# A change to a kernel

A Trainium2 kernel in Tile. Each change is traced through the code before it is run; then its result is given, and at the end why.

## The inputs

From the reference program:

~~~python
D_MODEL = 1024
BATCH = 1
SEQ = 1024
DEPTH = 2
N_MIXERS = 4
N_PER_MIXER = tuple((DEPTH - m + N_MIXERS - 1) // N_MIXERS for m in range(N_MIXERS))
PLE_DIM = 256
ROPE_THETA = 10000.0
EPS = 1e-6
Q_BLOCK = 128
D_FF = (-((-8 * D_MODEL) // 3) + 255) // 256 * 256
GLA_HEADS = 4
GLA_DK = D_MODEL // 2
GLA_DV = D_MODEL
GLA_HK = GLA_DK // GLA_HEADS
GLA_HV = GLA_DV // GLA_HEADS
GLA_RANK = 16
GLA_TAU = 16.0
GLA_CHUNK = 64
GLA_IN = 2 * GLA_DK + 2 * GLA_DV + 2 * GLA_RANK
DIFF_HEAD_DIM = 64
DIFF_HEADS = D_MODEL // (2 * DIFF_HEAD_DIM)
DIFF_IN = 3 * D_MODEL
SSD_D_INNER = 2 * D_MODEL
SSD_HEAD_DIM = 64
SSD_HEADS = SSD_D_INNER // SSD_HEAD_DIM
SSD_GROUPS = 8
SSD_STATE = 128
SSD_CONV = 5
SSD_CHUNK = 128
SSD_CONV_DIM = SSD_D_INNER + 2 * SSD_GROUPS * SSD_STATE
SSD_IN = SSD_D_INNER + SSD_CONV_DIM + 2 * SSD_HEADS
DIL_PAIRS = ((128, 1), (512, 4), (2048, 16))
DIL_GROUPS = len(DIL_PAIRS)
DIL_HEADS = 16
DIL_HEAD_DIM = 64
DIL_IN = 3 * DIL_GROUPS * DIL_WIDTH
~~~

The reference program's inputs, by name, type and shape:

~~~text
x: float32 [1, 1024, 1024]
p: float32 [2, 1, 1024, 256]
norm_mix: float32 [2, 1024]
norm_ffn: float32 [2, 1024]
ffn_w_in: float32 [2, 1024, 5632]
ffn_w_out: float32 [2, 2816, 1024]
ple_norm: float32 [2, 1024]
ple_w_gate: float32 [2, 1024, 1024]
ple_w_proj: float32 [2, 256, 1024]
gla_w_in: float32 [1, 1024, 3104]
gla_w_gate_f: float32 [1, 16, 512]
gla_b_gate_f: float32 [1, 512]
gla_w_gate_b: float32 [1, 16, 512]
gla_b_gate_b: float32 [1, 512]
gla_g_out: float32 [1, 256]
gla_w_out: float32 [1, 1024, 1024]
diff_w_in: float32 [1, 1024, 3072]
diff_g_q: float32 [1, 2, 64]
diff_g_k: float32 [1, 2, 64]
diff_lam_q1: float32 [1, 64]
diff_lam_k1: float32 [1, 64]
diff_lam_q2: float32 [1, 64]
diff_lam_k2: float32 [1, 64]
diff_g_sub: float32 [1, 128]
diff_w_out: float32 [1, 1024, 1024]
ssd_w_in: float32 [0, 1024, 6208]
ssd_conv_w: float32 [0, 5, 4096]
ssd_conv_b: float32 [0, 4096]
ssd_dt_bias_f: float32 [0, 32]
ssd_a_log_f: float32 [0, 32]
ssd_dt_bias_b: float32 [0, 32]
ssd_a_log_b: float32 [0, 32]
ssd_d: float32 [0, 32]
ssd_g_norm: float32 [0, 2048]
ssd_w_out: float32 [0, 2048, 1024]
dil_w_in: float32 [0, 1024, 9216]
dil_g_q: float32 [0, 3, 64]
dil_g_k: float32 [0, 3, 64]
dil_w_out: float32 [0, 1024, 1024]
~~~

## The kernel

This version passes the check below. Parts that the changes do not touch are left out, as marked.

~~~python
import itertools
import math
from contextlib import ExitStack
import concourse.bass as bass
import concourse.tile as tile
from concourse import mybir
from concourse._compat import with_exitstack
F32 = mybir.dt.float32
F32R = mybir.dt.float32r
U32 = mybir.dt.uint32
AF = mybir.ActivationFunctionType
ALU = mybir.AluOpType
AX = mybir.AxisListType
PSUM = bass.MemoryType.PSUM
DRAM = bass.MemoryType.DRAM
P = 128
S = 1024
D = 1024
KT = D // P
NT = S // P
DFF = 2816
NJ = DFF // P
NG = NJ // 2
EPS = 1e-6
GH = 4
GDV = 256
CH = 64
NC = S // CH
TAU = 16.0
Q_SCALE = 128 ** -0.5
PACE, PACE_END = 0.67, 0.72
DH = 8
LAMBDA_INIT = 0.8 - 0.6 * math.exp(-0.3)
# ... lines 34 to 40 stand in the diff
"""
def f32(ap):
    return ap.bitcast(F32)
def sl(i, n=P):
    return slice(i * n, (i + 1) * n)
def both(pair, *idx):
    return pair[0][idx], pair[1][idx]
@with_exitstack
def kernel_body(
    ctx: ExitStack,
    tc: tile.TileContext,
    x, p, norm_mix, norm_ffn, ffn_w_in, ffn_w_out, ple_norm, ple_w_gate, ple_w_proj,
    gla_w_in, gla_w_gate_f, gla_b_gate_f, gla_w_gate_b, gla_b_gate_b, gla_g_out, gla_w_out,
    diff_w_in, diff_g_q, diff_g_k, diff_lam_q1, diff_lam_k1, diff_lam_q2, diff_lam_k2,
    diff_g_sub, diff_w_out,
    c_ident, c_mask, c_rope,
    out,
    dbg=None,
):
    nc = tc.nc
    x = x[0]
    out = out[0]
    const = ctx.enter_context(tc.tile_pool(name="const", bufs=1))
    praw = ctx.enter_context(tc.tile_pool(name="praw", bufs=4))
    pw = ctx.enter_context(tc.tile_pool(name="pw", bufs=6))
    ph = ctx.enter_context(tc.tile_pool(name="ph", bufs=8))
    tiny = ctx.enter_context(tc.tile_pool(name="tiny", bufs=4))
    psA = ctx.enter_context(tc.tile_pool(name="psA", bufs=2, space=PSUM))
    psB = ctx.enter_context(tc.tile_pool(name="psB", bufs=4, space=PSUM))
    dram = ctx.enter_context(tc.tile_pool(name="dram", bufs=1, space=DRAM))
    mhalf = const.tile([P, 8], F32, name="mhalf")
    bg = const.tile([P, 2, GH], F32, name="bg")
    rs = const.tile([P, GH, NT], F32, name="rs")
    ls = const.tile([P, 2], F32, name="ls")
    neglam = const.tile([P, 1], F32, name="neglam")
    const.tile([P, 24], F32, name="pad0")
    tiny.tile([P, 8], F32, tag="pad", name="pad1")
    ident = const.tile([P, P], F32, name="ident")
    nc.sync.dma_start(ident, c_ident)
    identr = const.tile([P, P], F32R, name="identr")
    nc.vector.tensor_copy(identr, ident)
    nc.vector.memset(mhalf, -0.5)
    def ptA(name):
        return psA.tile([P, 2, 512], F32, tag="A", name=name)
    def ptB(name):
        return psB.tile([P, 512], F32, tag="B", name=name)
    def ht(name, shape=None):
        return ph.tile([P] + (shape or [D]), F32, tag="h", name=name)
    def rawt(name, shape=None):
        return praw.tile([P] + (shape or [D]), F32, tag="raw", name=name)
    def open_pool(name, side="left"):
        return tc.alloc_tile_pool(name=name, bufs=1, side=side, reuse_waits="tile")
    def hi_lo(src, hi, lo, lo_eng=None):
        nc.scalar.copy(hi, src)
        (lo_eng or nc.vector).tensor_tensor(lo, src, f32(hi), ALU.subtract)
    def load_w(src, shape, name, pair=None, lo_eng=None):
        raw = rawt(name + "_raw", shape)
        nc.sync.dma_start(raw, src)
        pair = pair or tuple(pw.tile([P] + shape, F32R, tag="w", name=f"{name}{i}") for i in range(2))
        hi_lo(raw, pair[0], pair[1], lo_eng or nc.gpsimd)
        return pair
    def w_cols(w, k0, nk, c0, ncol):
        return w[k0 * P:(k0 + nk) * P, c0:c0 + ncol].rearrange("(k p) f -> p k f", p=P)
    def load_cols(w, k0, nk, c0, ncol, name):
        return load_w(w_cols(w, k0, nk, c0, ncol), [nk, ncol], name)
    def block_t(pool, name, bufs=2):
        return pool.tile([P, 4, D], F32R, tag="x", name=name, bufs=bufs)
    def load_wout(w, pools, bufs, name, engs, lead=1):
        wo, raw = [], {}
        for k in range(-1, KT):
            for i in range(0 if k < 0 else k + lead, min(k + lead + 1, KT)):
                raw[i] = rawt(f"{name}{i}_raw")
                nc.sync.dma_start(raw[i], w[sl(i), :])
            if k >= 0:
                if k % 4 == 0:
                    blk = [block_t(pools[k // 4], f"{name}{k}{z}", bufs) for z in range(2)]
                wo.append(both(blk, ALL, k % 4))
                hi_lo(raw.pop(k), *wo[k], engs[k % len(engs)])
            yield wo
    def mm3(ps, lhs, rhs, start, stop, **kw):
# ... lines 121 to 124 left out
    def rstd_of(ss, n, scale, name):
        r = tiny.tile([P, n], F32, tag=f"rstd{n}", name=name)
        nc.gpsimd.tensor_scalar(r, ss, scale, EPS, ALU.mult, ALU.add)
# ... lines 128 to 170 left out
    def gla(hx, hx_pool, gain):
# ... lines 172 to 201 left out
        class W:
            def __init__(self, c0, ncol, name, pool=pw, tag="w", src=w_in, kt=KT):
                self.c0, self.ncol, self.name, self.pool, self.tag, self.src, self.kt = c0, ncol, name, pool, tag, src, kt
                self.nk = min(KT, 1024 // ncol)
                self.raw, self.pair = {}, {}
            def load(self, parts=None):
                for i in parts or self.parts():
                    self.raw[i] = rawt(f"{self.name}_raw{i}", [self.nk, self.ncol])
                    nc.sync.dma_start(self.raw[i], w_cols(self.src, i * self.nk, self.nk, self.c0, self.ncol))
            def split(self, i, eng=nc.gpsimd):
                raw = self.raw.pop(i)
                pools = [(self.pool, self.tag), (self.pool, self.tag) if self.kt == KT else (ph, "h")]
                pair = tuple(z.tile([P, self.nk, self.ncol], F32R, tag=tag, name=f"{self.name}_{i}{j}")
# ... lines 215 to 217 left out
                for c in range(2):
                    eng.tensor_tensor(*(z[:, sl(c, self.nk * self.ncol // 2)] for z in flat), ALU.subtract)
# ... lines 220 to 224 left out
        def trans_proj(w, dst, key, nm):
            t = ht(nm + "T", [2, 512])
# ... lines 227 to 281 left out
        def v_out(h):
            def emit(t, ps):
                v = pool.tile([P, 2, GDV], F32, tag="v", name=f"v{h}_{t}", bufs=7)
# ... lines 285 to 287 left out
        def r_out(h):
            def emit(t, ps):
                r = pool.tile([P, 2, GDV], F32, tag="r", name=f"r{h}_{t}", bufs=2)
# ... lines 291 to 293 left out
        def jobs(names):
            offs = {"q": (0, P), "k": (512, P), "v": (1024, GDV), "r": (2048, GDV)}
            ws = [W(offs[n][0] + h * offs[n][1], offs[n][1], f"w{n}{h}") if n != "p" else
                  W(0, D, "wp0", src=ple_w_proj[0], kt=2) for n, h in names]
# ... lines 298 to 302 left out
            for j, (n, h) in enumerate(names):
# ... lines 304 to 307 left out
                elif n == "p":
# ... lines 309 to 333 left out
            st["end"] = True
        st = {}
# ... lines 336 to 338 left out
        def ga(h, d, half):
            st["gt", h, d, half] = tmp = rawt(f"gt{h}{d}{half}", [2, 512])
            nc.scalar.activation(tmp[:, 0, :], st["gp", h, d, half], AF.Abs, bias=bg[:, d, h:h + 1])
        def gn(h, d, half):
            nc.vector.tensor_scalar(st["gt", h, d, half][:, 1, :], st.pop(("gp", h, d, half)), bg[:, d, h:h + 1], 0.0,
                                    ALU.add, ALU.min)
        def gx(h, d, half):
            tmp = st["gt", h, d, half]
            nc.scalar.activation(tmp[:, 0, :], tmp[:, 0, :], AF.Exp, scale=-1.0)
        def gl(h, d):
            for half in range(2):
                tmp = st["gt", h, d, half]
                nc.scalar.activation(tmp[:, 0, :], tmp[:, 0, :], AF.Ln, bias=1.0)
        def gs(h, d, half, eng=nc.gpsimd):
            tmp = st["gt", h, d, half]
            eng.tensor_tensor(tmp[:, 1, :], tmp[:, 1, :], tmp[:, 0, :], ALU.subtract)
        def gc(h, d, half):
            if (h, d) not in gate:
                gate[h, d] = (ht(f"B{h}_{d}"), pool.tile([P, 4, NT], F32, tag="mid", name=f"mid{h}_{d}", bufs=4))
            Bh, la = gate[h, d][0][:, sl(half, 512)], st.pop(("gt", h, d, half))[:, 1, :]
            f = slice(None, None, 1 - 2 * d)
            nc.vector.tensor_tensor_scan(Bh[:, f], gcon["reset"], la[:, f], 0.0, ALU.mult, ALU.add)
        def gd(h, d):
# ... lines 362 to 364 left out
            mid, end = one(CH - 1 + d), one(P - 1 if d == 0 else 0)
            nc.gpsimd.tensor_scalar(m[:, 0, :], mid, 1.0 / TAU, None, ALU.mult)
            nc.gpsimd.tensor_scalar(m[:, 1, :], mid, -1.0 / TAU, None, ALU.mult)
            nc.gpsimd.tensor_tensor(m[:, 2, :], end, mid, ALU.subtract)
            a, nxt = (slice(0, NT - 1), slice(1, NT))[::1 - 2 * d]
            nc.gpsimd.tensor_tensor(m[:, 2, a], m[:, 2, a], mid[:, nxt], ALU.add)
# ... lines 371 to 441 left out
        def w(x):
# ... lines 443 to 448 left out
            else:
                y = prev(x)
                nc.vector.scalar_tensor_tensor(w_, st["w", y], alpha(y), ps, ALU.mult, ALU.add)
# ... lines 452 to 471 left out
        def oad(x):
            h, d, t = x
            if d == 0:
# ... lines 475 to 478 left out
                else:
                    nc.vector.tensor_tensor(o, ob[:, t, :], ps, ALU.add)
# ... lines 481 to 484 left out
        def og(x):
            h, d, t = x
            if d == 0:
# ... lines 488 to 491 left out
                if t == NT - 1 or h == GH - 1:
                    nc.gpsimd.tensor_scalar(rs[:, h, c], rs[:, h, c], 1.0 / GDV, EPS, ALU.mult, ALU.add)
                    nc.gpsimd.tensor_tensor(rs[:, h, c], rs[:, h, c], mhalf[:, c], op=ALU.pow)
        core = {"e0": lambda x: e(x, 0), "e1": lambda x: e(x, 1), "q": q, "k": k, "hi": hi, "lo": lo, "kup": kup, "kuh": kuh,
                "kul": kul, "vvh": vvh, "vvl": vvl, "sp": sp, "sev": sev, "cp": cp, "ph": ph_, "pl": pl, "up": up, "w": w,
# ... lines 497 to 502 left out
        def split_z():
            wz["pair"] = pair = tuple(pw.tile([P, KT, P], F32R, tag="w", name=f"wz{i}") for i in range(2))
# ... lines 505 to 511 left out
        wv = W(1024, GDV, "wv0", ph, "h")
# ... lines 513 to 515 left out
        def LX(t):
            xs[t] = ht(f"x{t}")
            nc.sync.dma_start(xs[t], x[sl(t), :])
        def GL():
# ... lines 520 to 544 left out
        def QK(n, half):
# ... lines 546 to 549 left out
            if half == 0:
                t = ht(n + "0T", [2, 512])
# ... lines 552 to 568 left out
        order = [
# ... lines 570 to 573 left out
            ("gc00", -12), ("sh", -2), ("oad", -2), ("gc01", -14), ("F", 0), ("gm00", -7), ("ph", -1),
# ... lines 575 to 579 left out
        go, hs, done, wo = {}, [], [], []
        def gate_l(t):
            new = ht if t < 2 else rawt
# ... lines 583 to 592 left out
        tiles = out_tiles(hs, x, wo, gate_l, gate_c, "go")
        calls, tick, LO, LEAD = 0, 0, len(steps), 7
        def core_step(s):
            nonlocal calls, tick
            for name, off in order:
# ... lines 598 to 608 left out
                elif name == "W":
# ... lines 610 to 612 left out
                elif name[0] == "g":
# ... lines 614 to 616 left out
                elif 0 <= i < len(steps):
                    core[name](steps[i])
        start_ops = {
            "LX": LX, "GL": GL, "SQ": SQ, "MU": MU, "TR": TR, "VM": VM, "ZM": ZM,
            "wvL": lambda i: wv.load((i,)), "wqL": wq.load, "wkL": wk.load, "zL": load_z, "wgL": load_gates, "CL": load_consts,
            "wvS": lambda i: wv.split(i), "wvV": lambda i: wv.split(i, nc.vector), "wqS": lambda: wq.split(0),
            "wkS": lambda: wk.split(0), "wqV": lambda: wq.split(0, nc.vector), "wkV": lambda: wk.split(0, nc.vector),
            "zS": split_z, "wgS": split_gates,
# ... lines 625 to 635 left out
                core_step(s)
        pool.release()
        return hs, itertools.chain(done, tiles)
    mid = {}
    def out_tiles(hs, h_dram, wo, load, comp, nm):
        src, pair = {}, {}
        for i in range(NT + 2):
            if i == 0:
                load(0)
            if i + 1 < NT:
                load(i + 1)
            if i < NT:
                hs.append(ht(f"{nm}h{i}"))
                nc.sync.dma_start(hs[i], h_dram[sl(i), :])
            if 1 <= i <= NT:
                pair[i - 1] = tuple(pw.tile([P, KT, P], F32R, tag="w", name=f"{nm}t{i}{j}") for j in range(2))
                transpose_t(src.pop(i - 1), pair[i - 1][0], pair[i - 1][1], f"{nm}t{i - 1}")
            if i < NT:
                src[i] = comp(i)
            if i >= 2:
                t = i - 2
                if (t, -1) in mid:
                    mid[t, -1]()
                for n in range(2):
                    ps = ptA(f"{nm}{t}{n}")[:, 0, :]
                    for k in range(KT):
                        mm3(ps, both(pair[t], ALL, k), both(wo[k], ALL, sl(n, 512)), k == 0, k == KT - 1)
                        if k % 2:
                            yield None
                    nc.vector.tensor_tensor(hs[t][:, sl(n, 512)], hs[t][:, sl(n, 512)], ps, ALU.add)
                    if (t, n) in mid:
                        mid[t, n]()
            yield i - 2
    def ffn(layer, hs, tiles, g, hx_pools, bufs, next_pool, early):
        w_in, w_out = ffn_w_in[layer], ffn_w_out[layer]
        h_mid = dram.tile([S, D], F32, name=f"h_mid{layer}")
        a_dram = dram.tile([8, NG, P, 2, 512], F32, name=f"a_dram{layer}")
        E = mybir.EngineType
        pool = open_pool(f"fx{layer}")
        T = {p: block_t(pool, f"f{layer}T{p}", 4) for p in (1, 2, 7, 6)}
        lo_half, hi_half = sl(0, 512), sl(1, 512)
        st = {}
        def nsq(t):
            nc.sync.dma_start(h_mid[sl(t), :], hs[t])
            if dbg is not None:
                nc.sync.dma_start(dbg[3 * layer, sl(t), :], hs[t])
            junk = pw.tile([P, D], F32, tag="w", name=f"nf{layer}{t}sq")
            ss = tiny.tile([P, 1], F32, tag="ss", name=f"nf{layer}{t}ss")
            nc.scalar.activation(junk, hs[t], AF.Square, accum_out=ss)
            st["r", t] = rstd_of(ss, 1, 1.0 / D, f"nf{layer}{t}r")
            st["xn", t] = junk if t == NT - 1 else hs[t]
        def nmul(t):
            nc.vector.scalar_tensor_tensor(st["xn", t], hs[t], st.pop(("r", t)), g, ALU.mult, ALU.mult)
            hs[t] = st.pop(("xn", t))
        def turn(src, t, i):
            ps = ptB(f"nf{layer}{t}t{i}").rearrange("p (k t) -> p k t", t=P)
            for k in range(4):
                nc.tensor.transpose(ps[:, k, :], src[:, sl(k)], ident)
            return ps
        def put(p, src, t, lo_eng=None):
            c = t // 2
            hi_lo(src.rearrange("p (k t) -> p k t", t=P) if len(src.shape) == 2 else src,
                  T[p][:, :, sl(c)], T[p][:, :, sl(4 + c)], lo_eng)
        def flat(ps):
            return ps.rearrange("p k t -> p (k t)")
        def put_x(t):
            if t % 2 == 0:
                for i, p in enumerate((1, 2)):
                    ps = turn(hs[t][:, sl(i, 512)], t, i)
                    put(p, ps, t)
                    nc.scalar.copy(hs[t][:, sl(i, 512)], flat(ps))
                return
            e, o = hs[t - 1], hs[t]
            a, b = (turn(o[:, sl(i, 512)], t, i) for i in range(2))
            t2 = pw.tile([P, 512], F32, tag="w", name=f"nf{layer}{t}t2")
            nc.scalar.copy(o[:, hi_half], flat(b))
            nc.vector.tensor_tensor(e[:, lo_half], flat(a), e[:, lo_half], ALU.subtract)
            nc.vector.tensor_tensor(o[:, lo_half], o[:, hi_half], flat(a), ALU.subtract)
            nc.vector.tensor_tensor(t2, o[:, hi_half], e[:, lo_half], ALU.subtract)
            nc.gpsimd.tensor_tensor(e[:, hi_half], e[:, hi_half], t2, ALU.subtract)
# ... lines 716 to 724 stand in the diff
            nc.sync.dma_start(r, w_cols(w_in, 4 * i, 4, c0, 256))
        def a_of(u, p):
            r0, r1 = st["raw", u, 0], st["raw", u, 1]
            if p in (5, 6):
# ... lines 729 to 744 stand in the diff
            a12 = a_of(u, 2)
            nc.gpsimd.tensor_tensor(a12, a12, a_of(u, 6), ALU.subtract)
        def split_a(u, p):
            src = a_of(u, p)
            st["a", u, p] = w = pw.tile([P, 2, 4, P], F32R, tag="w", name=f"f{layer}_{u}w{p}")
            hi_lo(src, w[:, 0], w[:, 1])
        def prod(u, p):
            bank = {2: "Z", 5: "Y", 3: "Y"}.get(p, "X")
            if p in (1, 2, 5):
                nm = f"f{layer}_{u}ps{p}"
                st[bank, u] = ptA(nm)[:, 0, :] if p == 1 else ptB(nm)
            ps = st[bank, u]
            w = st.pop(("a", u, p))
            for k in range(4):
                mm3(ps, (w[:, 0, k], w[:, 1, k]), (T[p][:, k, lo_half], T[p][:, k, hi_half]), k == 0 and p in (1, 2, 5), k == 3,
                    skip_group_check=True)
        def evac(u, p):
            u1, u2, u5 = (st["cr"].rearrange("p a (b c) -> p (a b) c", c=512)[:, 3 * (u % 2) + i, :] for i in range(3))
            X, Y, Z = (st.get((b, u)) for b in "XYZ")
            jp = u // 2
            if p in (1, 6, 5):
                nc.scalar.copy(*{1: (u1, X), 6: (u2, X), 5: (u5, Y)}[p])
                if p != 5 or u > 1:
                    return
            if u < 2 and p in (7, 5):
                if p == 7:
                    return
            i, z, part, ps = {2: (0, 0, u1, Z), 7: (1, 1, u5, X), 5: (1, 1, u5, X), 3: (0, 1, u2, Y), 4: (1, 0, None, X)}[p]
            if u % 2 == 0:
                if ("sil", jp, i) not in st:
                    st["sil", jp, i] = ht(f"f{layer}_{jp}sil{i}", [2, 512])
                sil = st["sil", jp, i][:, z, :]
                if part is not None:
                    nc.vector.tensor_tensor(sil, part, ps, ALU.add)
                nc.scalar.activation(sil, ps if part is None else sil, AF.Silu)
            else:
                sil = st["sil", jp, i][:, z, :]
                if part is not None:
                    nc.vector.tensor_tensor(part, part, ps, ALU.add)
                nc.vector.tensor_tensor(sil, sil, ps if part is None else part, ALU.mult)
                if p == 4:
                    later_o.extend(sums_o(jp))
        later_o = []
        def sums_o(jp):
            (x21, x11), (x22, x12) = ((z[:, 0, :], z[:, 1, :]) for z in (st.pop(("sil", jp, i)) for i in range(2)))
            tmp = {}
            def sums(i):
                if i == 0:
                    s12 = ht(f"f{layer}_{jp}o", [2, 512])
                    tmp["s1"], tmp["s2"] = s12[:, 0, :], s12[:, 1, :]
                    nc.vector.tensor_tensor(tmp["s1"], x21, x22, ALU.add)
                elif i == 1:
                    nc.vector.tensor_tensor(x21, x11, x21, ALU.subtract)
                elif i == 2:
                    nc.vector.tensor_tensor(tmp["s2"], tmp["s1"], x11, ALU.subtract)
                else:
                    nc.vector.tensor_tensor(x12, x12, tmp["s2"], ALU.subtract)
            def split(p):
                src = {1: x11, 7: x21, 2: x12, 4: x22, 3: x12}.get(p)
                pair = ht(f"f{layer}_{jp}o{p}", [2, 512]).bitcast(F32R)
                hi_lo(tmp["s1" if p == 5 else "s2"] if src is None else src, pair[:, 0, :], pair[:, 1, :])
                nc.sync.dma_start(a_dram[p, jp], f32(pair))
            return [lambda f=f, i=i: f(i) for f, i in ((sums, 0), (sums, 1), (split, 1), (sums, 2), (split, 7), (split, 2), (split, 4),
                                                       (sums, 3), (split, 5), (split, 6), (split, 3))]
        Y = lambda *pt: [("y",) + z for z in pt]
        seq = [(0, 1), "M", (0, 2), "X", (1, 1), *Y((5, 0)), (1, 2), *Y((5, 2), (3, 0), (4, 0)), (0, 6),
               *Y((5, 4), (3, 2)), (1, 6), *Y((5, 6), (3, 4), (4, 2)), (0, 7), *Y((3, 6), (4, 4)), (1, 7), *Y((4, 6)),
               (0, 5), (1, 5), (0, 3), (1, 3), (0, 4), (1, 4)]
        for u in range(2, NJ):
            seq += [(u, p) for p in (1, 2, 6, 5, 7, 3, 4)]
        prods = [z for z in seq if len(z) == 2]
        def prepare(n):
            u, p = prods[n]
            if p == 1 and u < NJ - 1:
                for i in range(2):
                    load_a(u + 1, i)
            if ("tmp", u) not in st and p in (5, 6, 7):
                sums_a(u)
            split_a(u, p)
            if p == 2:
                st["a12", u] = True
# ... lines 826 to 832 stand in the diff
        def open_out():
            for i in range(4):
                st["blk", i] = pool.tile([P, 4, D], F32, tag="x", name=f"f{layer}blk{i}", bufs=4)
        def b_row(i, j):
            return st["blk", i][:, j, :] if j < 4 else st["blk", 2][:, 2 * i + j - 4, :]
        def load_b(g, i, j):
            nc.sync.dma_start(b_row(i, j), w_out[sl(2 * (chunks[g][0] + j) + i), :])
        def b_of(p, j):
            if p in (1, 7, 2, 3):
                return b_row(p in (2, 3), j)[:, hi_half if p in (7, 3) else lo_half]
            return st["blk", 3].rearrange("p a (b c) -> p (a b) c", c=512)[:, j, :]
        def load_a_pair(n):
            g, p, j = osteps[n]
            st["oa", n] = a = praw.tile([P, 2, 512], F32R, tag="raw", name=f"f{layer}o{n}a")
            nc.sync.dma_start(f32(a), a_dram[p, chunks[g][0] + j])
        def split_o(n):
            g, p, j = osteps[n]
# ... lines 850 to 860 stand in the diff
                sub(b(7), b(3), b(7))
        def out_step(n):
            g, p, j = osteps[n]
            last = j == chunks[g][1] - 1
            if j == 0 and p == 1:
                st["X"] = [z[:, i, :] for z in [ptA(f"f{layer}o{g}x{i}") for i in range(2)] for i in range(2)]
                st["Y"] = [ptB(f"f{layer}o{g}y{i}") for i in range(4)]
            if j == 0 and p == 2 and g == len(chunks) - 1:
                st["Y"] = [z[:, i, :] for z in [ptA(f"f{layer}o{g}z{i}") for i in range(2)] for i in range(2)]
            acc = st["X" if p in (1, 6, 7, 4) else "Y"]
            a, b = st.pop(("oa", n)), st.pop(("ob", n))
            for r in range(4):
                mm3(acc[r], (a[:, 0, sl(r)], a[:, 1, sl(r)]), (b[:, 0, :], b[:, 1, :]), j == 0 and p in (1, 5, 2), last,
                    skip_group_check=True)
                if last and r % 2:
                    for i in (r - 1, r):
                        add_o(g, p, i, acc[i])
        def add_o(g, p, r, ps):
            h = {1: (1, 0), 2: (1, 0), 5: (0, 1), 7: (0, 1), 6: (1, 1), 3: (1, 1), 4: (0, 0)}[p]
            t, half = 2 * r + h[0], h[1]
            if t not in out_h:
                out_h[t] = ht(f"f{layer}h{t}")
            h = out_h[t][:, sl(half, 512)]
            if g == 0 and p in (1, 5, 6, 4):
                nc.scalar.copy(h, ps)
            else:
                nc.vector.tensor_tensor(h, h, ps, ALU.add)
        def residual():
            for t in TILES:
                z = pw.tile([P, D], F32, tag="w", name=f"f{layer}hm{t}")
                nc.sync.dma_start(z, h_mid[sl(t), :])
                yield
                nc.vector.tensor_tensor(out_h[t], out_h[t], z, ALU.add)
        with tc.manual_schedule(engines={E.PE, E.DVE, E.Activation, E.Pool}):
            at = {"mul": 0, "put": 0}
            def advance(t, n):
                if n < 0:
                    while at["mul"] < t:
                        nmul(at["mul"])
                        at["mul"] += 1
                else:
                    behind = t - at["put"]
                    for _ in range(behind if n == 1 or t == NT - 1 else behind > 1):
                        if at["put"] < at["mul"]:
# ... lines 905 to 910 stand in the diff
                for n in (-1, 0, 1):
                    mid[t, n] = lambda t=t, n=n: advance(t, n)
            for t in tiles:
                if t is None or t < 0:
                    continue
                if t == NT - 2:
                    for i in range(2):
                        load_a(0, i)
                nsq(t)
            T.update((p, block_t(hx_pools[i % len(hx_pools)], f"f{layer}T{p}", bufs)) for i, p in enumerate((5, 3, 4)))
            st["cr"] = block_t(hx_pools[-1], f"f{layer}cr", bufs).bitcast(F32)
            n = 0
            ready = 3
            for z in seq:
                if z == "M":
                    nmul(NT - 1)
                elif z == "X":
                    put_x(NT - 1)
                elif len(z) == 3:
                    put_y(*z[1:])
                else:
                    while ready < min(n + (4 if n < 6 else 5), len(prods)):
                        prepare(ready)
                        ready += 1
                    if n == len(prods) - 6:
# ... lines 936 to 944 stand in the diff
                        split_o(0)
                    if n == len(prods) - 2:
                        split_o(1)
# ... lines 948 to 969 stand in the diff
                    next(later, None)
                if n == 50:
                    res = residual()
                if n >= 50 and n % 2 == 0:
                    next(res, None)
                out_step(n)
                if g == len(chunks) - 1 and (p, j) == (4, chunks[g][1] - 1):
                    early(0, out_h)
                if g == len(chunks) - 1 and (p, j) == (2, 1):
                    early(1, out_h)
            for _ in later:
                pass
            pool.release()
        return [out_h[t] for t in range(NT)]
    TILES = (0, 2, 4, 6, 1, 3, 5, 7)
    PLACE = {t: i for i, t in enumerate(TILES)}
    def ple_weights(layer, pools, bufs):
        blk = [block_t(pools[i % len(pools)], f"pg{layer}{i}", bufs) for i in range(4)]
        wgt = []
        def load():
            raw = {}
            for i in range(KT + 1):
                if i < KT:
                    raw[i] = pw.tile([P, D], F32, tag="w", name=f"pw{layer}{i}_raw")
                    nc.sync.dma_start(raw[i], ple_w_gate[layer][sl(i), :])
                k = i - 1
                if k >= 0:
                    wgt.append(both(blk[2 * (k // 4):2 * (k // 4) + 2], ALL, k % 4))
                    hi_lo(raw.pop(k), *wgt[k])
                yield
        return wgt, load()
    class Ple:
        def __init__(self, layer, g, wgt):
            self.layer, self.g, self.wgt, self.st = layer, g, wgt, {}
        def sq(self, t):
            nm = f"pn{self.layer}{t}"
            xn = pw.tile([P, D], F32, tag="w", name=nm + "xn")
            ss = tiny.tile([P, 1], F32, tag="ss", name=nm + "ss")
            nc.scalar.activation(xn, self.hs[t], AF.Square, accum_out=ss)
            self.st["xn", t] = xn, rstd_of(ss, 1, 1.0 / D, nm + "r")
        def mul(self, t):
            norm_mul(*self.st["xn", t], self.hs[t], self.g)
        def tr(self, t):
            nm = f"pn{self.layer}{t}"
            self.st["pair", t] = pair = tuple(pw.tile([P, KT, P], F32R, tag="w", name=f"{nm}{i}") for i in range(2))
            transpose_t(self.st.pop(("xn", t))[0], *pair, nm)
        def load(self, t):
            if t < NT:
                self.st["pp", t] = pp = self.scr.tile([P, D], F32, tag="pp", name=f"pl{self.layer}{t}pp", bufs=2)
                nc.sync.dma_start(pp, pp_dram[self.layer][sl(t), :])
        def gate(self, t, n, w=512):
            pair = self.st["pair", t]
            self.st["g", t, n] = ps = ptA(f"pl{self.layer}{t}g{n}")[:, 0, 0:w]
            for k in range(KT):
                mm3(ps, both(pair, ALL, k), both(self.wgt[k], ALL, sl(n, w)), k == 0, k == KT - 1)
        def add(self, t, n, w=512):
            sig = self.scr.tile([P, 512], F32, tag="sig", name=f"pl{self.layer}{t}s{n}", bufs=2)[:, 0:w]
            nc.scalar.activation(sig, self.st.pop(("g", t, n)), AF.Sigmoid)
            pp, h = (z[:, sl(n, w)] for z in (self.st["pp", t], self.hs[t]))
            nc.vector.tensor_tensor(sig, sig, pp, ALU.mult)
            nc.vector.tensor_tensor(h, h, sig, ALU.add)
        def nsq(self, t):
            nm = f"nd{t}"
            last = PLACE[t] == NT - 1
            junk = (pw if last else praw).tile([P, D], F32, tag="w" if last else "raw", name=nm + "sq")
            ss = tiny.tile([P, 1], F32, tag="ss", name=nm + "ss")
            nc.scalar.activation(junk, self.hs[t], AF.Square, accum_out=ss)
            self.st["nx", t] = self.hs[t] if 4 <= PLACE[t] < NT - 1 else junk, rstd_of(ss, 1, 1.0 / D, nm + "r")
        def nmul(self, t):
            norm_mul(*self.st["nx", t], self.hs[t], self.g2)
        def ntr(self, t, hx):
            transpose_t(self.st.pop(("nx", t))[0], *hx_t(hx, PLACE[t]), f"nd{t}")
    class Values:
        def __init__(self):
            self.raws, self.wv = {}, {}
            self.dram = dram.tile([S, D], F32, name="v_dram")
        def load(self, b, i):
            if b < 4:
                self.raws[b, i] = r = rawt(f"dwv{b}{i}_raw", [4, 256])
                nc.sync.dma_start(r, w_cols(diff_w_in[0], 4 * i, 4, 2 * D + b * 256, 256))
        def split(self, b, i):
            if b < 4:
                self.wv[b, i] = tuple(ht(f"dwv{b}{i}{j}", [4, 256]) for j in range(2))
                hi_lo(self.raws.pop((b, i)), *(w.bitcast(F32R) for w in self.wv[b, i]))
        def blocks(self, hx, between):
            for b in range(4):
                for half in range(2):
# ... lines 1057 to 1071 left out
                    v = pw.tile([P, 4, 256], F32, tag="w", name=f"dvo{b}{half}")
# ... lines 1073 to 1075 left out
    def diff(hx, hx_pools, h_dram, val, between):
# ... lines 1077 to 1087 left out
        def constants():
# ... lines 1089 to 1091 left out
            nc.vector.tensor_reduce(ls, lam[:, 4:6, :], AX.X, ALU.add)
            nc.scalar.activation(ls, ls, AF.Exp)
            nc.vector.tensor_tensor(neglam, ls[:, 1:2], ls[:, 0:1], ALU.subtract)
            nc.vector.tensor_scalar(neglam, neglam, -LAMBDA_INIT, None, ALU.add)
        N = DH * NT
        DRAIN = 0
        wq, wv, kst, qs, vs, st = {}, {}, {}, {}, {}, {}
# ... lines 1099 to 1105 left out
        def split_v(h):
            if h < DH:
                vs[h] = tuple(pw.tile([P, NT, P], F32R, tag="w", name=f"dv{h}{j}") for j in range(2))
# ... lines 1109 to 1117 left out
        def split_hi(hh, i):
            if hh < DH:
                src, tag = (ph, "h") if hh % 2 else (pw, "w")
                pair = tuple(src.tile([P, 4, 256], F32R, tag=tag, name=f"dw{hh}{i}{j}") for j in range(2))
                wq[hh, i] = pair
                nc.scalar.copy(pair[0], raws[hh, i])
        def split_lo(hh, i, eng, part=None):
            if hh < DH:
                pair, raw = wq[hh, i], raws[hh, i]
                c = ALL if part is None else sl(part, 2)
                eng.tensor_tensor(pair[1][:, c], raw[:, c], f32(pair[0][:, c]), ALU.subtract)
# ... lines 1129 to 1141 left out
        def ex(i, c):
            m, l = st["mx", i]
            st["e", i, c] = e = ht(f"da{i}e{c}", [2, 512])
# ... lines 1145 to 1152 left out
        def d(i):
            e = st["e", i, 0]
            (nc.gpsimd if i >= N - DRAIN else nc.vector).scalar_tensor_tensor(e, st.pop(("e", i, 1)), st.pop(("cf", i)), e, ALU.mult, ALU.add)
# ... lines 1156 to 1211 left out
        def sq(u):
            ps = st.pop(("dp", u))[:, 0:256]
            tmp = rawt(f"dp{u}tmp", [4, 256])
            st["p", u] = tmp
            nc.scalar.copy(tmp[:, 1, :], ps)
            nc.scalar.activation(tmp[:, 0, :], ps, AF.Square)
        def red(u):
            st["ss4", u] = ss = tiny.tile([P, 4], F32, tag="ss4", name=f"dp{u}ss")
            nc.vector.tensor_reduce(ss, g4(st["p", u][:, 0, :]), AX.X, ALU.add)
# ... lines 1221 to 1228 left out
        def ab(u):
            tmp, rope = st["p", u], st.pop(("rope", u))
            qk, a, b = tmp[:, 1, :], tmp[:, 2, :], tmp[:, 3, :]
# ... lines 1232 to 1235 left out
        def add(u):
            tmp = st["p", u]
            nc.gpsimd.tensor_tensor(tmp[:, 2, :], tmp[:, 2, :], tmp[:, 3, :], ALU.add)
# ... lines 1239 to 1270 left out
        stages = {"S0": lambda i: qkt(i, 0), "S1": lambda i: qkt(i, 1), "max0": lambda i: mx(i, 0), "max1": lambda i: mx(i, 1),
# ... lines 1272 to 1275 left out
                  "mm": pmm, "sq": sq, "red": red, "rstd": rstd, "n": n, "g": g, "ab": ab, "add": add,
# ... lines 1277 to 1282 left out
        order = [
# ... lines 1284 to 1287 left out
            ("V", 0), ("tqc", 7), ("hi0", -2), ("max0", 0), ("oc", -2), ("add", 9), ("wA1", 6), ("d", -1), ("W", 0),
            ("P", 0), ("S1", 0), ("hlh", 9), ("max1", 0), ("V", 0), ("exp0", 0), ("V", 0), ("g", 10), ("T1", -2),
            ("hll", 9), ("hi1", -2), ("mm", 11), ("wE1", 6), ("ab", 10), ("P", 0), ("sq", 11), ("exp1", 0), ("wL1", 7),
            ("add", 10), ("wQ0", 7), ("lo0", -2), ("wD1", 6), ("T0", -1), ("S0", 1), ("ob", -2), ("vD", -1), ("T1", -1),
# ... lines 1292 to 1311 left out
        def period(m):
            for name, off in order:
# ... lines 1314 to 1325 left out
                if name[0] in "wv":
                    i, end = (m + off) / 4, DH
# ... lines 1328 to 1330 left out
                elif name in ("AV", "oc", "ob", "ocp", "sq2", "orr", "out"):
                    i, end = m + off, N // 2
                else:
                    i, end = 2 * m + off, N
                if 0 <= i < end:
                    stages[name](i)
        do = {}
        def ple_proj():
# ... lines 1339 to 1347 left out
            def split(i):
                pair = pw.tile([P, 2, 2, 256], F32R, tag="w", name=f"pp1h{i}")
# ... lines 1350 to 1376 left out
        with tc.manual_schedule(engines={E.PE, E.DVE, E.Activation, E.Pool}):
            gen = val.blocks(hx, between)
            for _ in range(6):
                piece()
            for m in range(-6, N // 2 + 4):
# ... lines 1382 to 1387 left out
                if m == N // 2 - 5:
                    hs, done = [], []
                    wgen = load_wout(w_out, hx_pools, 2, "dwo", (nc.gpsimd,))
                    wo = next(wgen)
                    tiles = out_tiles(hs, h_dram, wo, load_o, do.pop, "do")
                if m == N // 2 + 1:
                    for _ in pgen:
                        pass
                for _ in range((m >= N // 2) + (m == N // 2)):
                    done.append(next(t for t in tiles if t is not None))
        pool.release()
        return hs, itertools.chain(done, tiles)
    hx_pool = open_pool("hxg", "right")
    hx = [half_tiles(hx_pool, i, "hxg", 4) for i in range(2)]
    hs, tiles = gla(hx, hx_pool, norm_mix[0])
    h_dram = dram.tile([S, D], F32, name="h_dram")
    for layer in range(2):
# ... lines 1405 to 1411 left out
        def early(i, out_h):
            it = ple["it"]
            it.hs = out_h
# ... lines 1415 to 1420 left out
        hs = ffn(layer, hs, tiles, g, pools, 4 // len(pools), ple_pool, early)
        dump(3 * layer + 1, hs)
# ... lines 1423 to 1426 left out
        it.hs = hs
        it.scr = scr = open_pool(f"ple{layer}")
        dst = h_dram if layer == 0 else out
        if layer == 0:
            val = Values()
            it.g2 = scr.tile([P, D], F32, name="g2")
            nc.sync.dma_start(it.g2, norm_mix[1].partition_broadcast(P))
        E = mybir.EngineType
        with tc.manual_schedule(engines={E.PE, E.DVE, E.Activation, E.Pool}):
            it.load(TILES[0])
            it.load(TILES[1])
            def store(t, c0, c1):
                for d in (dst,) if dbg is None else (dst, dbg[3 * layer + 2]):
                    nc.sync.dma_start(d[sl(t), c0:c1], hs[t][:, c0:c1])
            for i, t in enumerate(TILES):
# ... lines 1442 to 1451 left out
                it.add(t, 0)
# ... lines 1453 to 1458 left out
                for n, w in ((2, 256), (3, 256)) if last else ((1, 512),):
                    it.gate(t, n, w)
                    it.add(t, n, w)
# ... lines 1462 to 1475 left out
        if layer == 0:
            hxd_pools = (hx0_pool, hx1_pool)
            hs, tiles = diff(hx_d, hxd_pools, h_dram, val, lambda i: it.ntr(TILES[4 + i], hx_d))
# ... lines 1479 to 1501 left out
def kernel(**inputs):
# ... lines 1503 to 1512 left out
    for name, a in given.items():
        arrays[f"in_{name}_dram"] = a
        args.append(nc.dram_tensor(f"in_{name}_dram", a.shape, _mybir.dt.from_np(a.dtype), kind="ExternalInput").ap())
    for i, (shape, dtype) in enumerate(_OUTS):
        dt = _mybir.dt.from_np(_np.dtype(dtype))
        args.append(nc.dram_tensor(f"out_{i}_dram", shape, dt, kind="ExternalOutput").ap())
# ... lines 1519 to 1522 left out
~~~

## The check

Each version is built for the chip and then run in the instruction-level simulator with its race detector on. The run must end, and the outputs must be finite and agree with the reference within bounds. A version can fail by a data race, a semaphore race, a deadlock, NaN or inf, wrong values, a read of memory that it has not written, or a refusal by the build. The simulator fills memory that was never written with NaN and refuses most reads of bytes that still belong to an earlier tile. Tile gives a tile its slot at its first write; tiles of one tag take their slots in the order in which the code first writes them, while other ready work may be reordered; a deadlock over slots is found when the kernel is built.

## Change 1, to the kernel above

~~~diff
--- before.py
+++ after.py
@@ -34,7 +34,7 @@
 ATT_SCALE = 64 ** -0.5
 ALL = slice(None)
 START = """
-GL LX6 LX7 SQ6 wvL0 wvL1 SQ7 MU6 LX5 LX3 MU7 wvV0 LX4 zL wgL wvS1 TR6 TR7 SQ5 SQ4 wqL VM7 MU5 LX2 SQ3 zS MU4 TR5 LX1 wgS
+LX6 GL LX7 SQ6 wvL0 wvL1 SQ7 MU6 LX5 LX3 MU7 wvV0 LX4 zL wgL wvS1 TR6 TR7 SQ5 SQ4 wqL VM7 MU5 LX2 SQ3 zS MU4 TR5 LX1 wgS
 MU3 VM6 TR4 VM5 wqV SQ2 wkL MU2 LX0 SQ1 TR3 SQ0 MU1 VM4 MU0 TR2 ZM1 TR1 wkS TR0 CL VM3 gm11 gm01 ZM0 ga11 gn11 Q1 ga01
 gm10 gx01 ga10 gm00 gx11 gn10 gx10 gn01 ga00 gn00 C-6 gx00 gl1 gl0 gs01 F gs10 gc10 K1 gs11 gc01 gs00 gc11 gc00 gd1 VM1
 C-5 Q0 gd0 K0 C-4 C-3 C-2 VM0 gal0 VM2 gal1 C-1
@@ -716,9 +716,7 @@
             put(6, t2, t)
             put(7, o[:, lo_half], t)
         def put_y(p, t):
-            src, eng = {5: (hs[t][:, lo_half], nc.vector), 4: (hs[t][:, hi_half], nc.vector),
-                        3: (hs[t + 1][:, hi_half], nc.vector if t == NT - 2 else nc.gpsimd)}[p]
-            put(p, src, t, eng)
+            put(p, {5: hs[t][:, lo_half], 4: hs[t][:, hi_half], 3: hs[t + 1][:, hi_half]}[p], t)
         def load_a(u, i):
             c0 = (u % 2) * DFF + (u // 2) * 256
             st["raw", u, i] = r = rawt(f"f{layer}_{u}a{i}", [4, 256])
@@ -729,16 +727,14 @@
                 return st["tmp", u][p - 5].rearrange("p (k c) -> p k c", c=P)
             return {1: r0[:, :, 0:P], 7: r0[:, :, P:256], 2: r1[:, :, 0:P], 3: r1[:, :, 0:P], 4: r1[:, :, P:256]}[p]
         def sums_a(u):
-            if u == 0:
-                st["tmp", u] = [st["cr"][:, 3, z] for z in (lo_half, hi_half)]
-            elif u == 1:
+            if u == 1:
                 st["tmp", u] = [st["cr"][:, 2, hi_half], st["cr"][:, 1, lo_half]]
             else:
-                tmp = ht(f"f{layer}_{u}s", [2, 512])
+                tmp = (pw if u == 0 else ph).tile([P, 2, 512], F32, tag="w" if u == 0 else "h", name=f"f{layer}_{u}s")
                 st["tmp", u] = [tmp[:, i, :] for i in range(2)]
             s1, s2 = a_of(u, 5), a_of(u, 6)
             a11, a21, a22 = a_of(u, 1), a_of(u, 7), a_of(u, 4)
-            nc.gpsimd.tensor_tensor(s1, a21, a22, ALU.add)
+            (nc.vector if u == 1 else nc.gpsimd).tensor_tensor(s1, a21, a22, ALU.add)
             nc.gpsimd.tensor_tensor(s2, s1, a11, ALU.subtract)
             nc.gpsimd.tensor_tensor(a21, a11, a21, ALU.subtract)
         def sums_a2(u):
@@ -826,7 +822,7 @@
             if ("a12", u) in st and ("tmp", u) in st:
                 del st["a12", u]
                 sums_a2(u)
-        chunks = ((0, 6), (6, 5))
+        chunks = ((0, 5), (5, 6))
         osteps = [(g, p, j) for g, (_, c) in enumerate(chunks)
                   for p in ((1, 5, 6, 3, 7, 4, 2) if g == len(chunks) - 1 else (1, 5, 6, 3, 7, 2, 4)) for j in range(c)]
         out_h = {}
@@ -850,11 +846,11 @@
             b = lambda q: b_of(q, j)
             sub = lambda dst, x, y: nc.vector.tensor_tensor(dst, x, y, ALU.subtract)
             st["ob", n] = z = pw.tile([P, 2, 512], F32R, tag="w", name=f"f{layer}o{n}b")
+            if p == 6:
+                sub(b(6), b(3), b(5))
             hi_lo(b(p), z[:, 0, :], z[:, 1, :])
             if p == 1:
                 sub(b(5), b(7), b(1))
-            elif p == 5:
-                sub(b(6), b(3), b(5))
             elif p == 6:
                 sub(b(4), b(2), b(6))
             elif p == 3:
@@ -905,6 +901,7 @@
                             put_x(at["put"])
                             at["put"] += 1
                     if (t, n) == (NT - 1, 0):
+                        sums_a(0)
                         for i in range(3):
                             prepare(i)
             for t in range(1, NT):
@@ -936,9 +933,9 @@
                         open_out()
                         bload = [(0, i, j) for i in range(2) for j in range(chunks[0][1])]
                     if n >= len(prods) - 6:
-                        for z0 in bload[:2 if n < len(prods) - 1 else 1]:
+                        for z0 in bload[:1 if n < len(prods) - 2 else 2]:
                             load_b(*z0)
-                        del bload[:2 if n < len(prods) - 1 else 1]
+                        del bload[:1 if n < len(prods) - 2 else 2]
                     if len(prods) - 5 <= n < len(prods) - 2:
                         load_a_pair(n - len(prods) + 5)
                     if n == len(prods) - 3:
@@ -948,22 +945,23 @@
                     prod(*z)
                     u, p = z
                     evac(u, p)
-                    if later_o:
-                        later_o.pop(0)()
+                    for _ in range(1 + (u == NJ - 2)):
+                        if later_o:
+                            later_o.pop(0)()
                     n += 1
             mid.clear()
             later = next_pool()
             for n, (g, p, j) in enumerate(osteps):
-                for _ in range(2):
-                    if later_o:
-                        later_o.pop(0)()
+                if later_o:
+                    later_o.pop(0)()
                 if n + 3 < len(osteps):
                     load_a_pair(n + 3)
                 if n + 2 < len(osteps):
                     split_o(n + 2)
                     g2, p2, j2 = osteps[n + 2]
-                    if p2 in (7, 2) and g2 + 1 < len(chunks) and j2 < chunks[g2 + 1][1]:
-                        bload.append((g2 + 1, int(p2 == 2), j2))
+                    if p2 in (7, 2) and g2 + 1 < len(chunks):
+                        end = chunks[g2 + 1][1] if j2 == chunks[g2][1] - 1 else j2 + 1
+                        bload += [(g2 + 1, int(p2 == 2), i) for i in range(j2, end)]
                 if bload:
                     load_b(*bload.pop(0))
                 if n >= 14 and n % 4 == 0:
~~~

### Trace

1. The hunks, in order.
- `START`: `LX6` moves before `GL`; tag `h`, sync queue.
- `put_y`: the `lo` of p=3 moves from GpSimd to VectorE; `T[3]`.
- `sums_a`: u=0 scratch leaves `cr[:, 3]` for a tag `w` tile (6 slots); `s1` of u=1 moves to VectorE.
- `chunks`: (0,5),(5,6); `osteps`, `b_row`, `a_dram`, PSUM tags A and B.
- `split_o`: `sub(b(6), b(3), b(5))` moves to the start of p=6; `blk` 3.
- `advance`: `sums_a(0)` at (7,0).
- `bload`: new pacing; tag `x` (4 slots).
- `later_o`: two pops at u=20, one per out step; tag `h` (8 slots).
- Chunk 1 loads: an extra row at the last j2.

2. `START`. `LX` writes `xs[6]` by DMA into a fresh `h` tile and needs nothing from `GL`. The body of `GL` is left out. `SQ6` still follows both.

3. `put_y` and `s1`. With `lo_eng=None`, `hi_lo` uses `nc.vector`. All operands are SBUF tiles starting at partition 0, so the two inputs share a quadrant. For u=1, `s1` is `cr[:, 2, hi_half]`, written by VectorE and then read by GpSimd for `s2`, a read-after-write on a pool tile that Tile tracks. Both are legal.

4. Early `sums_a(0)`: are the inputs there, and is the order right? `load_a(0, i)` runs at `t == NT - 2`, yielded at the end of i=8; `mid[7, 0]` runs in i=9, so the raws exist. `sums_a` writes `s1`, `s2` and `a21 = a11 - a21`. `a11` is untouched, so `split_a(0, 1)` is right. In `prepare(1)`, `split_a(0, 2)` reads `a12` first; then `a12` and `tmp` are both in `st`, so `sums_a2(0)` overwrites `a12` for p=3. `("tmp", u) not in st` prevents a second `sums_a(0)` at `prepare(4)`. The values are the same as before.

5. Does the extra `w` tile exhaust the six slots? The product order is 01, 02, 11, 12, 06, 16, 07, 17, 05, 15, 03.
- At (7,0): `pair[7]` (2), tmp, w01, w02, w11 = 6. The n=1 matmuls of tile 7 need no new `w` tile and free the pair.
- `nsq(7)`: junk, kept as `hs[7]`; 5.
- n=0: w12 makes 6; `prod(0,1)` needs `T[1]`, written by even tiles only, complete after `put_x(6)`; it frees w01.
- n=1: w06 makes 6; `prod(0,2)` frees w02. "X": `t2` makes 6 and is freed by `put(6, t2, t)`.
- n=2: w16 makes 6, w11 is freed. n=3: w07 makes 6, w12 is freed. n=4: w17 makes 6, w06 is freed.
- n=5: w05 makes 6; that split is the last read of tmp; w16 is freed.
- n=6 prepares two: junk, w07, w17, w05, w15, w03 = 6.
Each request is met by a release earlier in program order. The count reaches 6 and never 7.

6. Chunk 0 weight loads. L = 14 + 20·7 = 154; `bload` holds 10 rows, (0,0,0..4) then (0,1,0..4). One each at L-6..L-3, two at L-2 and L-1, eight in all; (0,1,3) and (0,1,4) go at out steps 0 and 1. `split_o(0)` at L-3 reads a row loaded at L-6, `split_o(1)` one from L-5, `split_o(2)` one from L-4, `split_o(4)` at step 2 one from L-2. Rows with i=1 are now first read at p=6, `split_o(10)` at step 8. Every row is written before its read.

7. Tag `x` slots. u=21 runs p = 1,2,6,5,7,3,4 at L-7..L-1, so `T[1]`, `T[2]`, `T[6]`, `T[7]` are freed after L-7, L-6, L-5, L-3. First writes: `blk` 0 at L-6, `blk` 3 at L-3 (`sub(b(5), ...)`, ahead of `prod(21,7)`, with two slots free), `blk` 2 and `blk` 1 at L-2. No write waits on a later product.

8. The moved `sub`. `b(5)`, `b(6)`, `b(4)` are one slot j of `blk` 3. The in-place update came after the p=5 split; it now comes just before the p=6 split, with nothing on slot j between. `b(3)` is the high half of row 1, which no printed `sub` overwrites. The result is unchanged.

9. Chunk 1 loads. Chunk 0 steps: p1 0-4, p5 5-9, p6 10-14, p3 15-19, p7 20-24, p2 25-29, p4 30-34; chunk 1 is 35-76. At n=18..21 rows (1,0,0..3) are appended after `split_o` of p7, the last reader of that row; at n=22 `end` = 6 adds j=4 and 5. Pops: j=4 at 22, (1,0,5) at 23, (1,1,0..3) at 24..27, (1,1,4) and (1,1,5) at 28 and 29. `split_o(35)` runs at n=33. `b_row` for j=5 gives indices 1 and 3 of `blk` 2, inside 4; the highest `w_out` block is 2·10+1 = 21 of 22. All twelve rows arrive in range.

10. `later_o` against tag `h`. The 11 items of jp=9 are queued at (19,4); one pop there and two per step at u=20 drain them. jp=10 is queued at n=153, with one pop; the other ten go at steps 0..9: split 1 at 1, split 7 at 3, split 2 at 4, split 4 at 5, split 5 at 7, split 6 at 8, split 3 at 9. At step 4 `add_o` opens four `out_h`: `sil` 0 was last read at step 3, leaving `sil` 1, `s12`, four `out_h` and two slots for pairs. Step 9 opens the other four; the pop of split 3 stands before `out_step(9)`, so `sil` 1 and `s12` have had their last reads, and the pairs are freed by their stores, which need no later compute. Eight slots suffice, with nothing spare.

11. `a_dram`. Chunk 0 reads jp 0..4, stored long before. The first read of jp=10 is step 40, loaded at n=37; the last store is issued at step 9. `a_dram` is a pool tile, so Tile orders store and load.

12. Tail timing. `residual` needs 9 calls at even n from 50 and ends at 66. `early(0)` now falls at 70 and `early(1)` at 72, one step sooner; their bodies are left out. The weight generator needs 9 calls, n=16..48. `start` and `last` follow `j == 0` and `chunks[g][1] - 1`, so each accumulation group keeps its opening matmul.

13. Weighing. No traced read precedes its write, the arithmetic is reordered without change, and no pool grows. The riskiest new access is the tag `w` tile of `sums_a(0)`, which holds the count at 6 until `split_a(0, 5)`; `w = st.pop(("a", u, p))` in `prod` and its matmuls free a slot before each next request. Next comes the eight-slot fit at step 9. A slot deadlock through omitted lines remains a possible fault; the version is expected to pass.

Verdict before the run: it passes the check (chance of passing: 83 in 100).

### Result

The version passed the check. It also gave the right result on a Trainium2 chip.

## Why change 1 passed

A near version read memory that it had not written, or went out of bounds:

~~~text
RuntimeError: Attempt to read data for sbuf tensor f0blk2_9722 (id: 1352) accessed memory that's potentially conflicting with
  - f0T6_5951 (line 107, id: 977)
~~~

From that version to this one:

~~~diff
--- before.py
+++ after.py
@@ -960,6 +960,7 @@
                     split_o(n + 2)
                     g2, p2, j2 = osteps[n + 2]
-                    if p2 in (7, 2) and g2 + 1 < len(chunks) and j2 < chunks[g2 + 1][1]:
-                        bload.append((g2 + 1, int(p2 == 2), j2))
+                    if p2 in (7, 2) and g2 + 1 < len(chunks):
+                        end = chunks[g2 + 1][1] if j2 == chunks[g2][1] - 1 else j2 + 1
+                        bload += [(g2 + 1, int(p2 == 2), i) for i in range(j2, end)]
                 if bload:
                     load_b(*bload.pop(0))
~~~

The near version broke in the weight prefetch for the second chunk. With `chunks = ((0, 5), (5, 6))` the second chunk has six rows per half, but its loads are triggered by the first chunk's steps, where `j2` runs 0..4 only. The line `end = chunks[g2 + 1][1] if j2 == chunks[g2][1] - 1 else j2 + 1` adds row 5 at `j2` = 4, so (1,0,5) is loaded at n=23 and (1,1,5) at n=29.

The near version queued one row per `j2` and never loaded those two. `b_row` maps them to `st["blk", 2][:, 2 * i + j - 4, :]`, indices 1 and 3, and the five-row first chunk fills indices 0 and 2 only. The first read of index 1 is in `split_o(40)` at n=38, likely the refused one; the message names the tiles, not the instruction. It says that `f0blk2_9722` read bytes still belonging to `f0T6_5951`, the earlier holder of that tag `x` slot. The rule comes from the check and the message: for most reads, bytes must be written under the new tile before they are read.

In the kernel before the change, `((0, 6), (6, 5))` protected the old lines: the longer chunk came first and `j2` covered all five later rows. The near version on a chip: not run.

The trace in hindsight. Step 9 decided the case: it followed `end` to rows (1,0,5) and (1,1,5), their pops at 23 and 29, and indices 1 and 3 of `blk` 2. Step 13 ranked the tag `w` scratch and the tag `h` fit as riskiest and did not name this load, which is where the near version broke. Step 7's order of first writes and releases agrees with the message, which pairs `blk` 2 with `T[6]`. Step 2 rested on the left-out body of `GL`, and step 12 on the left-out bodies of `early` and `next_pool`. The result settles the open doubt of a slot deadlock: the version built and ran.

To carry over. When chunk sizes change and one chunk's loop index triggers the loads of the next chunk, list every row that the next chunk reads and find the load of each, above all where the next chunk is the longer one.
